# A change to a kernel

A Trainium2 kernel in raw Bass. Each change is traced through the code before it is run; then its result is given, and at the end why.

## The inputs

From the reference program:

~~~python
D_MODEL = 1024
BATCH = 1
SEQ = 512
DEPTH = 2
GRID_W = 64
CTX_LEN = 256
HEAD_DIM = 64
ROPE_BASE = 10000.0
NORM_EPS = 1e-6
NEG_INF = -1e30
F32 = jnp.float32
A_HEADS = 4
A_KV_HEADS = 2
A_GROUP = A_HEADS // A_KV_HEADS
A_WINDOW = 128
A_BLOCK = 128
B_HEADS = 4
B_QK_DIM = 64
B_V_DIM = 2 * B_QK_DIM
B_BLOCK = 128
C_HEADS = 4
C_QK_DIM = 32
C_V_DIM = 2 * C_QK_DIM
C_CHUNK = 128
A_Q = A_HEADS * HEAD_DIM
A_KV = A_KV_HEADS * HEAD_DIM
B_QK = B_HEADS * 2 * B_QK_DIM
B_V = B_HEADS * B_V_DIM
C_QK = C_HEADS * C_QK_DIM
C_V = C_HEADS * C_V_DIM
SPLIT_SIZES = (A_Q, A_KV, A_KV, B_QK, B_QK, B_V, C_QK, C_QK, C_V, C_V)
IN_WIDTH = sum(SPLIT_SIZES)
SPLIT_POINTS = tuple(int(s) for s in np.cumsum(SPLIT_SIZES)[:-1])
MIX_WIDTH = A_Q + B_V + C_V
D_FF = 2816
CONV_W = 3
N_MOD = 6
kernel_name = "hybrid_parallel_groups_diffusion_trunk"
_drawn_inputs = setup_inputs
def setup_inputs(seed: int = 0) -> dict:
    key = jax.random.key(seed)
    ks = jax.random.split(key, 20)
    nrm = lambda k, shape, s: jax.random.normal(k, shape, F32) * s
    gam = 1.0 - 2.0 ** (-5.0 - np.arange(C_HEADS))
    logit0 = jnp.asarray(np.log(gam / (1.0 - gam)).astype(np.float32))
    return {
        "x": nrm(ks[0], (BATCH, SEQ, D_MODEL), 1.0),
        "c": nrm(ks[1], (BATCH, D_MODEL), 1.0),
        "ctx": nrm(ks[2], (BATCH, CTX_LEN, D_MODEL), 1.0),
        "c_ctx": nrm(ks[3], (D_MODEL,), 1.0),
        "w_mod": nrm(ks[4], (DEPTH, D_MODEL, N_MOD * D_MODEL), D_MODEL ** -0.5),
        "b_mod": nrm(ks[5], (DEPTH, N_MOD * D_MODEL), 0.01),
        "norm1_g": 1.0 + nrm(ks[6], (DEPTH, D_MODEL), 0.01),
        "norm2_g": 1.0 + nrm(ks[7], (DEPTH, D_MODEL), 0.01),
        "w_in": nrm(ks[8], (DEPTH, D_MODEL, IN_WIDTH), D_MODEL ** -0.5),
        "w_out": nrm(ks[9], (DEPTH, MIX_WIDTH, D_MODEL), MIX_WIDTH ** -0.5),
        "attn_sink": nrm(ks[10], (DEPTH, A_HEADS), 0.5),
        "diff_lambda": nrm(ks[11], (DEPTH, 4, B_QK_DIM), 0.1),
        "diff_subln_g": 1.0 + nrm(ks[12], (DEPTH, B_V_DIM), 0.01),
        "ret_decay_logit": logit0[None, None, :] + nrm(ks[13], (DEPTH, 2, C_HEADS), 0.01),
        "w_up": nrm(ks[14], (DEPTH, D_MODEL, 2 * D_FF), D_MODEL ** -0.5),
        "conv_w": nrm(ks[15], (DEPTH, CONV_W, 2 * D_FF), CONV_W ** -0.5),
        "conv_b": nrm(ks[16], (DEPTH, 2 * D_FF), 0.01),
        "w_down": nrm(ks[17], (DEPTH, D_FF, D_MODEL), D_FF ** -0.5),
        "final_g": 1.0 + nrm(ks[18], (D_MODEL,), 0.01),
    }
def setup_inputs(seed=0):
    import zlib
    import numpy as np
    out = dict(_drawn_inputs(seed))
    spreads = {}
    factors = {'norm1_g': 7.457,
     'norm2_g': 5.979,
     'attn_sink': 8.0,
     'diff_subln_g': 22.355,
     'conv_b': 6.992,
     'final_g': 31.833}
    for name, (base, spread) in spreads.items():
        noise = np.random.default_rng([zlib.crc32(name.encode()), seed]).standard_normal(out[name].shape)
        drawn = base * np.exp(spread * noise) if base else spread * noise
        out[name] = __import__('jax').numpy.asarray(drawn.astype(out[name].dtype))
    for name, factor in factors.items():
        out[name] = (out[name] * factor).astype(out[name].dtype)
    return out
~~~

## The kernel

This version passes the check below. Parts that the changes do not touch are left out, as marked.

~~~python
from contextlib import ExitStack
import math
import numpy as np
import concourse.bass as bass
from concourse import mybir
F32 = mybir.dt.float32
F32R = mybir.dt.float32r
ACT = mybir.ActivationFunctionType
ALU = mybir.AluOpType
AXX = mybir.AxisListType.X
P = 128
D, KD8, LAT, CTX, LAYERS = 1024, 8, 512, 256, 2
TOK = LAT + CTX
EPS = 1e-6
GRID_W, ROPE_BASE = 64, 10000.0
FF, KH = 2816, 11
HD = 64
SCALE = HD ** -0.5
CQ = 32
T_KA, T_KB, T_KR, T_VA, T_GR, T_QA, T_QB, T_QR, N_IN = 0, 1, 5, 6, 13, 15, 17, 21, 22
N_KV = 13
V_A, V_B, V_C, V_G, V_W = 0, 128, 640, 896, 1152
# ... lines 23 to 26 left out
BM, N1, N2, CW, SG, SK, DZ, VL = 0, 96, 112, 128, 304, 305, 309, 319
K_ID, K_S64, K_S32, K_ONE, K_BAND, K_BD, K_KJ, K_SC, K_W = 0, 128, 256, 384, 512, 896, 1152, 1154, 1163
R_C64, R_S64, R_C32, R_S32, R_C1, R_C2, R_DP, R_DN, R_MG, R_ML, R_W = (
    0, 512, 1024, 1536, 2048, 2176, 2304, 2432, 2560, 2688, 2816)
# ... lines 31 to 92 left out
def trunk(nc, xin, cin, cbin, wk8, wk11, wmod, vin, finalg, lamin, kin, rin, out):
    base, seg_at, n, a8, a11 = {}, {}, 0, 0, 0
    for l in range(LAYERS):
        for name, cnt, k in SEGS:
            seg_at[l, name] = (n, cnt, k, a8 if k == 8 else a11)
            n += cnt
            if k == 8:
                a8 += cnt
            else:
                a11 += cnt
# ... lines 103 to 108 stand in the diff
    with stack:
        def sb(name, cols, dt=F32, rows=P):
            return stack.enter_context(nc.sbuf_tensor(name, [rows, cols], dt))
        xT = sb("xT", KD8 * TOK)[:, :].rearrange("p (k t) -> p k t", k=KD8)
        with ExitStack() as own:
            hT = own.enter_context(nc.sbuf_tensor("hT", [P, 2 * KD8 * TOK], F32R))
        with ExitStack() as own:
            vtok = own.enter_context(nc.sbuf_tensor("vtok", [P, 6 * V_W], F32))
            hm = own.enter_context(nc.sbuf_tensor("attn_scratch", [P, 2 * KD8 * TOK - 6 * V_W], F32))
        hold = sb("hT_bytes", 2 * KD8 * TOK)
        with ExitStack() as own:
            gT = own.enter_context(nc.sbuf_tensor("gT", [P, 2 * KH * TOK], F32R))
        pTt = sb("pT", N_IN * TOK)
        raw = [sb(f"raw{j}", KH * P) for j in range(2)]
        wsp = [sb(f"wsplit{j}", 2 * KH * P, F32R) for j in range(2)]
        tm = sb("tmp", 2 * TOK + 2 * D)
        mraw = [sb(f"modraw{j}", KD8 * P) for j in range(2)]
        kc = sb("consts", K_W)
# ... lines 127 to 133 left out
        qdec = sb("qdec", 256)
        mdec = sb("mdec", 512)
        kdec = sb("kdec", 8)
        gch = sb("gch", 2)
        lg = sb("lg", 20)
# ... lines 139 to 141 left out
        fsc = sb("fsc", 8)
# ... lines 143 to 148 left out
        G = [stack.enter_context(nc.psum_tensor(f"G{j}", [P, 1024], F32)) for j in range(2)]
        X0 = stack.enter_context(nc.psum_tensor("X0", [P, 1024], F32))
        X1 = stack.enter_context(nc.psum_tensor("X1", [P, 1024], F32))
        hTv = hT[:, :].rearrange("p (s k t) -> p s k t", s=2, k=KD8)
        gTv = gT[:, :].rearrange("p (s k t) -> p s k t", s=2, k=KH)
        pT = pTt[:, :].rearrange("p (k t) -> p k t", k=N_IN)
        mix = pTt[:, T_VA * TOK:T_VA * TOK + 6 * D].rearrange("p (t f) -> p t f", t=6)
        ysb = mix[:, :, 768:1024].rearrange("p n (h e) -> p n h e", h=4)
        ysq = tm[:, 0:1536].rearrange("p (n h e) -> p n h e", n=6, h=4)
# ... lines 158 to 166 stand in the diff
              for j in range(2)]
        first_mod = pTt[:, 0:16 * D].rearrange("p (m c) -> p m c", m=16)
        cb = tm[:, 2 * TOK:2 * TOK + 2 * D].rearrange("p (c k) -> p c k", c=2)
        sq, sacc = tm[:, 0:TOK], tm[:, TOK:2 * TOK]
        msv = msum[:, :].rearrange("p (m c) -> p m c", c=2)
        csv = csil[:, :].rearrange("p (k c) -> p k c", k=KD8)
        mvl = [modv[:, 96 * l:96 * l + 96].rearrange("p (m c) -> p m c", c=2) for l in range(LAYERS)]
        Avl = [Amul[:, 32 * l:32 * l + 32].rearrange("p (w k c) -> p w k c", w=2, k=KD8) for l in range(LAYERS)]
        rope = tm[:, 0:R_W]
# ... lines 176 to 181 stand in the diff
            return vec[:, l * VL + a:l * VL + a + w]
        def sem(name):
            return stack.enter_context(nc.semaphore(name))
        c_landed, v_landed, x_landed = sem("c_landed"), sem("vectors_landed"), sem("x_landed")
        ropeld = sem("rope_tables_loaded")
        w_landed = [sem(f"weights_landed{j}") for j in range(2)]
        w_hi, w_lo = sem("weights_hi"), sem("weights_lo")
        used = sem("unit_multiplied")
        ev = sem("unit_evacuated")
        m_landed = [sem(f"mod_landed{j}") for j in range(2)]
        m_first = [sem(f"first_mod_landed{j}") for j in range(8)]
        m_used = sem("mod_unit_multiplied")
# ... lines 194 to 200 left out
        vsd, hid, hlo = sem("scaled_ready"), sem("operand_hi"), sem("operand_lo")
# ... lines 202 to 205 left out
        tabs_a = sem("table_exps")
# ... lines 207 to 213 left out
        for l in range(LAYERS):
            o = Layer()
            o.rot, o.rsin, o.rcos, o.rdone = (sem(f"{x}{l}") for x in ("rot", "rope_sin", "rope_cos", "roped"))
            o.vt, o.vc = sem(f"values_turned{l}"), sem(f"values_copied{l}")
            o.tab = sem(f"tables{l}")
            o.sc = [sem(f"scores{c}_{l}") for c in range(2)]
            o.nb = [sem(f"negmax{c}_{l}") for c in range(2)]
            o.ex = [sem(f"exp{c}_{l}") for c in range(2)]
            o.es = [sem(f"sink_exp{c}_{l}") for c in range(2)]
# ... lines 223 to 230 left out
        def unit_loop(eng, l, name, body, head=0, tail=0):
            cnt = seg_at[l, name][1]
            tail += (cnt - head - tail) % 2
            for r in range(head):
                body(r, 0)
            if cnt - head - tail:
                with eng.Fori(0, (cnt - head - tail) // 2) as i:
                    body(head, i)
                    body(head + 1, i)
            for r in range(cnt - tail, cnt):
                body(r, 0)
        def flat(ap):
            return ap.rearrange("p a t -> p (a t)")
        block = stack.enter_context(nc.Block())
        @block.sync
        def _(sp):
            def weights(l, name, head=0, tail=0):
                n0, cnt, k, a0 = seg_at[l, name]
                src = wk8 if k == 8 else wk11
                def load(r, i):
                    n = n0 + r
                    if n >= 2:
                        sp.wait_ge(w_lo, 2 * i + (n - 1))
                    row = src[a0 + r] if isinstance(i, int) else flat(
                        src[bass.ds(2 * i + (a0 + r), 1)].rearrange("o p c -> p o c"))
                    sp.dma_start(raw[n % 2][:, 0:k * P], row).then_inc(w_landed[n % 2], 16)
                unit_loop(sp, l, name, load, head=2 if n0 == 0 else 0)
            def mod(m, i=0):
                if m >= 2:
                    sp.wait_ge(m_used, 2 * i + (m - 1))
                row = wmod[m + 16] if isinstance(i, int) else flat(
                    wmod[bass.ds(2 * i + (m + 16), 1)].rearrange("o p c -> p o c"))
                sp.dma_start(mraw[m % 2][:, :], row).then_inc(m_landed[m % 2], 16)
            sp.dma_start(cs[:, :], cin).then_inc(c_landed, 16)
            sp.dma_start(kc[:, :], kin).then_inc(c_landed, 16)
            sp.dma_start(cb[:, :, :].rearrange("p c k -> p (c k)"), cbin).then_inc(cb_landed, 16)
            for j in range(8):
                sp.dma_start(first_mod[:, 2 * j:2 * j + 2, :],
                             wmod[2 * j:2 * j + 2].rearrange("m p c -> p m c")).then_inc(m_first[j], 16)
                if j == 0:
                    sp.dma_start(vec[:, :], vin).then_inc(v_landed, 16)
                    sp.dma_start(fing[:, :], finalg).then_inc(v_landed, 16)
                    sp.dma_start(mraw[0][:, 0:512], lamin).then_inc(v_landed, 16)
# ... lines 274 to 319 stand in the diff
                        if hf == 0:
                            sp.wait_ge(L[0].ml, 8)
                            sp.dma_start(cb[:, :, :].rearrange("p c k -> p (c k)"), cbin).then_inc(cb_landed, 16)
                        n0, cnt, _, a0 = seg_at[l, f"up{hf}"]
                        with sp.Fori(0, cnt // 2) as i:
                            for j in range(2):
                                sp.wait_ge(w_lo, 2 * i + (n0 + j - 1))
                                sp.dma_start(raw[(n0 + j) % 2][:, 0:KD8 * P], flat(
                                    wk8[bass.ds(2 * i + (a0 + j), 1)].rearrange("o p c -> p o c"))
                                ).then_inc(w_landed[(n0 + j) % 2], 16)
                            for j in range(2):
                                mod(36 + cnt * hf + j, i)
                    else:
                        weights(l, f"up{hf}")
                    weights(l, f"down{hf}")
            for k in range(KD8):
                sp.wait_ge(fin, k + 1)
                sp.dma_start(out[:, k, :], pT[:, 8 + k, 0:LAT]).then_inc(stored, 16)
# ... lines 338 to 363 stand in the diff
                for j in range(nt):
                    if j >= 2:
                        pool.wait_ge(o.at, j - 1)
                    qj = pT[:, T_QR, j * P:(j + 1) * P]
                    nc.gpsimd.tensor_tensor(
                        tm[:, 2048 + 512 * (j % 2):2560 + 512 * (j % 2)].rearrange("p (h c) -> p h c", h=4),
                        qj.unsqueeze(1).to_broadcast([P, 4, P]),
                        kc[:, K_BD:K_BD + 256:64].unsqueeze(2).to_broadcast([P, 4, P]),
                        ALU.mult).then_inc(o.qd, 1)
                    if j >= 2:
                        pool.wait_ge(o.y, j - 1)
                    for d in range(2):
                        nc.gpsimd.tensor_tensor(tm[:, 512 + 256 * (j % 2) + P * d:][:, 0:P], qj,
                                                qdec[:, d * P:(d + 1) * P], ALU.mult).then_inc(o.qd, 1)
# ... lines 378 to 382 left out
                nc.gpsimd.tensor_tensor(yg, yg, spread(48, 64), ALU.subtract).then_inc(o.gp, 1)
                pool.wait_ge(o.gp, 1)
                nc.gpsimd.tensor_tensor(ysq[:, 0:nt], yg, yg, ALU.mult).then_inc(o.gp, 1)
# ... lines 386 to 389 left out
                nc.gpsimd.tensor_tensor(yg, yg, spread(24, 64), ALU.mult).then_inc(o.gp, 1)
                pool.wait_ge(o.gp, 4)
                nc.gpsimd.tensor_tensor(mix[:, 0:nt, 768:1024], mix[:, 0:nt, 768:1024], vt[:, 0:nt, V_G:V_G + 256],
                                        ALU.mult).then_inc(o.gp, 1)
# ... lines 394 to 398 left out
                nc.gpsimd.tensor_tensor(mb, mb, spread(0, P), ALU.mult).then_inc(o.gp, 1)
# ... lines 400 to 402 left out
        def _(act):
            def split_hi(l, name, r, i=0):
                n0, cnt, k, _ = seg_at[l, name]
                if isinstance(i, int) and r >= cnt:
                    nxt = order[order.index((l, name)) + 1:][:1]
                    if nxt:
                        split_hi(*nxt[0], r - cnt)
                    return
                n = n0 + r
                act.wait_ge(w_landed[n % 2], 16 * i + 16 * (n // 2 + 1))
                if n >= 2:
                    act.wait_ge(used, 2 * i + (n - 1))
                nc.scalar.activation(wsp[n % 2][:, 0:k * P], raw[n % 2][:, 0:k * P], ACT.Copy).then_inc(w_hi, 1)
            def splits_only(l, name):
                unit_loop(act, l, name, lambda r, i: split_hi(l, name, r + 2, i), tail=2)
            def square(ni, k, width, kk=None):
# ... lines 419 to 423 left out
                nc.scalar.activation(sq[:, 0:width], flat(xT[:, bass.ds(k, 1), 0:width]), ACT.Square).then_inc(sqd, 1)
            def squares(l, name, ni, width):
                n0 = seg_at[l, name][0]
                def body(r, i):
                    act.wait_ge(used, 2 * i + (n0 + r + 1))
                    split_hi(l, name, r + 2, i)
                    act.wait_ge(ev, 2 * i + (n0 + r + 1))
                    square(ni, r if isinstance(i, int) else 2 * i + r, width)
                unit_loop(act, l, name, body, head=2, tail=2)
            def root(ni, nt):
                nc.scalar.activation(dummy[:, ni:ni + 1], eps[:, :], ACT.Sqrt)
                act.wait_ge(ssd, ni + 1)
                nc.scalar.activation(rsd[:, 0:nt], X1[:, 0:nt], ACT.Sqrt, bias=eps[:, 0:1],
                                     scale=1.0 / D).then_inc(srt, 1)
            def operand(ni, w, gr):
                for k in range(KD8):
                    act.wait_ge(vsd, 8 * ni + k + 1)
                    for g, (a, b) in enumerate(gr):
                        ins = nc.scalar.activation(hTv[:, 0, k, a:b], tm[:, (k % 2) * TOK + a:(k % 2) * TOK + b],
                                                   ACT.Identity, bias=mvl[ni // 2][:, 24 * w + k, g:g + 1])
                    ins.then_inc(hid, 1)
# ... lines 445 to 449 left out
            for k in range(KD8):
                square(0, k, TOK)
            act.wait_ge(start_v, 3)
            nc.scalar.activation(cst[:, 20:40], cst[:, 0:20], ACT.Exp, scale=-1.0).then_inc(start_a, 1)
            nc.scalar.activation(cst[:, 44:48], cst[:, 40:44], ACT.Exp).then_inc(start_a, 1)
            act.wait_ge(start_v, 4)
            nc.scalar.activation(cst[:, 50:70], cst[:, 70:90], ACT.Ln).then_inc(start_a, 1)
            for l in range(LAYERS):
                o = L[l]
                root(2 * l, 6)
                if l == 0:
# ... lines 461 to 496 stand in the diff
                    act.wait_ge(o.y, j + 1)
                    nc.scalar.activation(mix[:, j, 768:1024], G[1][:, 512 * (j % 2):512 * (j % 2) + 256],
                                         ACT.Copy).then_inc(o.yc, 1)
                steps = attention_steps(l)
                groups, ends = turn_groups(steps)
                def copy_out(t):
                    s, c, _, w, col = groups[t]
# ... lines 504 to 508 left out
                    if kind == "B":
                        if t:
                            act.wait_ge(o.oe, t)
                        first = nc.scalar.activation(tm[:, 2944:2944 + P], X1[:, 0:P], ACT.Square,
                                                     scale=inv, accum_out=ssb[:, 4 * q + h:4 * q + h + 1])
                    first.then_inc(o.oe, 1)
                for s in range(len(steps) + 1):
# ... lines 516 to 528 left out
                    if s >= 1:
                        for t in range(ends[s - 2] if s >= 2 else 0, ends[s - 1]):
# ... lines 531 to 534 left out
                            nc.scalar.activation(WT[t % 2][:, 0:nk], X0[:, 0:nk], ACT.Copy).then_inc(o.te, 1)
# ... lines 536 to 538 left out
                for i, f in enumerate(FMT):
                    act.wait_ge(o.mt, i + 1)
                    nc.scalar.activation(hTv[:, 0, f, 0:nt * P], (X0, X1)[i % 2][:, 0:nt * P], ACT.Copy,
                                         scale=fsc[:, f:f + 1]).then_inc(o.mh, 1)
# ... lines 543 to 581 left out
        def _(dve):
            chain = [0]
            def link(ins):
                chain[0] += 1
                ins.then_inc(dv, 1)
                dve.wait_ge(dv, chain[0])
# ... lines 588 to 629 left out
            def mod(row, tile, n, done, before):
                for c in range(n):
                    if before is not None and c == 0:
                        dve.wait_ge(*before)
                    ins = nc.vector.scalar_tensor_tensor(
                        (X0, X1)[c][:, :], row, 1.0, cb[:, c, :], ALU.mult, ALU.mult,
                        accum_out=msv[:, bass.ds(tile, 1), c:c + 1].rearrange("p a c -> p (a c)"))
                ins.then_inc(done, 1)
# ... lines 638 to 682 left out
            nc.vector.tensor_scalar(cst[:, 70:90], cst[:, 20:40], 1.0, None, ALU.add).then_inc(start_v, 1)
            lam_init = [0.8 - 0.6 * math.exp(-0.3 * l) for l in range(LAYERS)]
# ... lines 685 to 690 left out
            for l in range(LAYERS):
# ... lines 692 to 699 left out
                operand(2 * l, 0, [(0, LAT), (LAT, TOK)])
                if l == 0:
                    ring_mod(0, 0, 2)
                    ring_mod(1, 0, 2)
                    with dve.Fori(0, 17) as i:
                        ring_mod(2, i, 2)
                        ring_mod(3, i, 2)
# ... lines 707 to 743 stand in the diff
                        link(nc.vector.tensor_tensor(dst, src, kc[:, K_BD:K_BD + 256], ALU.mult))
                        nc.vector.scalar_tensor_tensor(states[:, d, to, :], states[:, d, prev, :], gch[:, d:d + 1],
# ... lines 746 to 752 stand in the diff
                    if j >= 2:
                        dve.wait_ge(o.y, j - 1)
                    nc.vector.tensor_tensor(tm[:, 1024 + 512 * (j % 2):1536 + 512 * (j % 2)],
                                            X0[:, 512 * (j % 2):512 * (j % 2) + 512], mdec[:, :],
                                            ALU.mult).then_inc(o.ad, 1)
                steps = attention_steps(l)
                groups, ends = turn_groups(steps)
                windowed = [sum(st[0] == "A" for st in steps[:s + 1]) for s in range(len(steps))]
                last_b = max(s for s, st in enumerate(steps) if st[0] == "B")
                for s in range(len(steps) + 1):
                    if s >= 1:
                        kind, h, q, spans, keys = steps[s - 1]
                        p, nk, m = (s - 1) % 2, P * len(keys), 2 * (s - 1)
                        if kind == "B":
# ... lines 767 to 771 left out
                            nc.vector.scalar_tensor_tensor(Pb[p][0][:, 0:nk], Pb[p][1][:, 0:nk], ES[:, m:m + 1],
                                                           Pb[p][0][:, 0:nk], ALU.mult, ALU.add).then_inc(o.wr, 1)
# ... lines 774 to 861 left out
        def _(pe):
            def norm(ni, nt):
                pe.wait_ge(sqa, 7 * ni + 7)
                for t in range(nt):
                    ins = nc.tensor.matmul(X1[:, t:t + 1], sacc[:, t * P:(t + 1) * P], ones[:, 0:1],
                                           start=True, stop=True)
                ins.then_inc(ssd, 1)
                pe.wait_ge(dgd, ni + 1)
                for a, b in ((0, LAT), (LAT, TOK))[:1 if nt == 4 else 2]:
                    ins = nc.tensor.matmul(X0[:, a:b], ones, dg[:, a:b], start=True, stop=True)
                ins.then_inc(rbd, 1)
            def multiply(l, name, r, i, rhs, gate=None, ks=None):
                n0, cnt, k, _ = seg_at[l, name]
                n = n0 + r
                pe.wait_ge(w_lo, 2 * i + (n + 1))
                if n >= 2:
                    pe.wait_ge(ev, 2 * i + (n - 1))
                gr = groups_of(l, name)
                ks = ks or list(range(k))
                for kn, kk in enumerate(ks):
                    if gate:
                        pe.wait_ge(gate[0], gate[1] + kn + 1)
                    for pi, (ws, xs) in enumerate(((0, 0), (0, 1), (1, 0))):
                        for a, b in gr:
                            ins = nc.tensor.matmul(G[n % 2][:, a:b], Wv[n % 2][ws][:, kk, :], rhs[:, xs, kk, a:b],
                                                   start=(kn == 0 and pi == 0), stop=(kn == k - 1 and pi == 2))
                ins.then_inc(used, 1)
            def segment(l, name, rhs, gate=None, ks=None):
                unit_loop(pe, l, name, lambda r, i: multiply(
                    l, name, r, i, rhs, gate if r == 0 and isinstance(i, int) else None, ks),
                    head=2 if gate else 0)
            pe.wait_ge(c_ready, 1)
            for j in range(8):
                pe.wait_ge(m_first[j], 16)
                wj = first_mod[:, 2 * j, :].rearrange("p (k m) -> p k m", k=KD8)
                for k in range(KD8):
                    ins = nc.tensor.matmul(G[0][:, 2 * j:2 * j + 2], wj[:, k, :], csv[:, k, :],
                                           start=(k == 0), stop=(k == KD8 - 1))
            ins.then_inc(m_pe, 1)
            for l in range(LAYERS):
                o = L[l]
# ... lines 903 to 936 stand in the diff
                    pe.wait_ge(o.qd, 3 * j + 1)
                    nc.tensor.matmul(X0[:, 512 * (j % 2):512 * (j % 2) + 512], pT[:, T_KR, j * P:(j + 1) * P],
                                     tm[:, 2048 + 512 * (j % 2):2560 + 512 * (j % 2)],
                                     start=True, stop=True).then_inc(o.at, 1)
                ret_scores(0)
                for j in range(nt):
# ... lines 943 to 946 left out
                    y = G[1][:, 512 * (j % 2):512 * (j % 2) + 256]
# ... lines 948 to 953 left out
                    for h in range(4):
                        ins = nc.tensor.matmul(y[:, 64 * h:64 * h + 64], tm[:, 1024 + 512 * (j % 2) + h * P:][:, 0:P],
                                               vt[:, j, V_C + 64 * h:V_C + 64 * h + 64], start=False, stop=(h == 3))
                    ins.then_inc(o.y, 1)
                steps = attention_steps(l)
                groups, ends = turn_groups(steps)
                def mix_values(t):
                    s, c, vcol, w, _ = groups[t]
                    keys = steps[s][4]
                    pe.wait_ge(o.te, t + 1)
                    if t >= 1:
                        pe.wait_ge(o.oe, t)
                    for i, kt in enumerate(keys):
                        ins = nc.tensor.matmul(X1[:, 0:w], WT[t % 2][:, i * P:(i + 1) * P], vt[:, kt, vcol:vcol + w],
# ... lines 968 to 973 stand in the diff
                        for c in range(2):
                            if s >= 1:
                                pe.wait_ge(o.ex[c], s)
                            b0 = HD * (c if kind == "B" else h)
                            tq, tk = (T_QB + h, T_KB + h) if kind == "B" else (T_QA + c, T_KA)
                            for sc0, k0, w, band in spans:
                                ins = nc.tensor.matmul(G[c][:, sc0:sc0 + w], pT[b0:b0 + HD, tq, q * P:(q + 1) * P],
                                                       pT[b0:b0 + HD, tk, k0:k0 + w], start=True, stop=band is None)
                                if band is not None:
                                    ins = nc.tensor.matmul(G[c][:, sc0:sc0 + w], ident, kc[:, band:band + w],
                                                           start=False, stop=True)
                            ins.then_inc(o.sc[c], 1)
                    if s >= 1:
                        for t in range(ends[s - 2] if s >= 2 else 0, ends[s - 1]):
                            _, c, _, _, _ = groups[t]
# ... lines 989 to 994 left out
                            for i in range(len(steps[s - 1][4])):
                                ins = nc.tensor.transpose(X0[:, i * P:(i + 1) * P],
                                                          Pb[(s - 1) % 2][c][:, i * P:(i + 1) * P], ident)
                            ins.then_inc(o.tr, 1)
# ... lines 999 to 1002 left out
                for i, f in enumerate(FMT):
# ... lines 1004 to 1007 left out
                    for t in range(nt):
                        ins = nc.tensor.transpose((X0, X1)[i % 2][:, t * P:(t + 1) * P], mix[:, t, f * P:(f + 1) * P], ident)
                    ins.then_inc(o.mt, 1)
                segment(l, "out", hTv, (o.ml, 0), FMT)
                norm(2 * l + 1, nt)
                for hf in range(2):
                    segment(l, f"up{hf}", hTv, (hlo, 16 * l + 8) if hf == 0 else None)
                    segment(l, f"down{hf}", gTv, (glo, (2 * l + hf) * KH))
# ... lines 1016 to 1021 stand in the diff
for _i in range(5):
    STATE_CHAIN.append((0, _F[_i], _F[_i + 1], _F[_i] if _i else None))
    STATE_CHAIN.append((1, _B[_i], _B[_i + 1], _B[_i] if _i else None))
def kernel(**inputs):
    import numpy as _np
    import concourse.bacc as _bacc
# ... lines 1028 to 1064 left out
    kin, rin = constants()
# ... lines 1066 to 1079 left out
~~~

## The check

Each version is built for the chip and then run in the instruction-level simulator with its race detector on. The run must end, and the outputs must be finite and agree with the reference within bounds. A version can fail by a data race, a semaphore race, a deadlock, NaN or inf, wrong values, a read of memory that it has not written, or a refusal by the build. The simulator fills memory that was never written with NaN and refuses most reads of bytes that still belong to an earlier tile.

## Change 1, to the kernel above

~~~diff
--- before.py
+++ after.py
@@ -103,6 +103,8 @@
     seg_end = {key: v[0] + v[1] for key, v in seg_at.items()}
     def groups_of(l, name):
         return [(0, LAT), (LAT, TOK)] if l == 0 or name == "in_kv" else [(0, LAT)]
+    def in_sbuf(l, t):
+        return seg_at[l, "in_kv"][0] + t + 1
     def tiles_of(l):
         return 6 if l == 0 else 4
     stack = ExitStack()
@@ -158,9 +160,9 @@
         vt = vtok[:, :].rearrange("p (t f) -> p t f", t=6)
         Pb = [[hm[:, (2 * p + c) * TOK:(2 * p + c + 1) * TOK] for c in range(2)] for p in range(2)]
         WT = [hm[:, (4 + p) * TOK:(5 + p) * TOK] for p in range(2)]
-        ropeA = [hm[:, j * LAT:(j + 1) * LAT] for j in range(2)]
-        ropeB = [hm[:, (2 + j) * LAT:(3 + j) * LAT] for j in range(2)]
-        dexp = hm[:, 2048:3072].rearrange("p (e c) -> p e c", e=8)
+        ropeA = [mraw[0][:, j * LAT:(j + 1) * LAT] for j in range(2)]
+        ropeB = [mraw[1][:, j * LAT:(j + 1) * LAT] for j in range(2)]
+        dback = tm[:, R_W:R_W + 512]
         states = hm[:, 0:3072].rearrange("p (d n e) -> p d n e", d=2, n=6)
         kdk = hm[:, 3072:4608].rearrange("p (d n e) -> p d n e", d=2, n=6)
         Wv = [[wsp[j][:, s * KH * P:(s + 1) * KH * P].rearrange("p (k m) -> p k m", k=KH) for s in range(2)]
@@ -176,6 +178,8 @@
         ident, ones = kc[:, K_ID:K_ID + P], kc[:, K_ONE:K_ONE + P]
         dg = pTt[:, (N_IN - 1) * TOK:N_IN * TOK]
         NB, LS, RC, ES = (sm[:, 72 * j:72 * j + 72] for j in range(4))
+        def value_bank(i):
+            return G[i] if i < 2 else (X1, G[0])[i % 2]
         order = [(l, name) for l in range(LAYERS) for name, _, _ in SEGS]
         FMT = [2, 3, 4, 5, 6, 7, 0, 1]
         def vecs(l, a, w):
@@ -274,46 +278,45 @@
                 if j == 4:
                     sp.dma_start(flat(xT), xin).then_inc(x_landed, 16)
             for l in range(LAYERS):
+                n0, cnt, _, a0 = seg_at[l, "in_kv"]
                 if l == 0:
-                    for name, per in (("in_kv", 4), ("in_q", 4)):
-                        n0, cnt, _, a0 = seg_at[l, name]
-                        m0 = 0 if name == "in_kv" else 20
-                        head = 2 if n0 == 0 else 0
-                        pairs = (cnt - head) // 2
-                        for r in range(head):
-                            sp.dma_start(raw[r][:, 0:KD8 * P], wk8[a0 + r]).then_inc(w_landed[r], 16)
-                        if name == "in_kv":
+                    for r in range(4):
+                        if r == 2:
                             sp.wait_ge(start_v, 3)
                             for m in range(4):
                                 mod(m)
-                            m0, pairs = 4, pairs - 1
-                            for r in (2, 3):
-                                sp.wait_ge(w_lo, r - 1)
-                                sp.dma_start(raw[r % 2][:, 0:KD8 * P], wk8[a0 + r]).then_inc(w_landed[r % 2], 16)
-                            head = 4
-                        with sp.Fori(0, pairs) as i:
-                            for j in range(2):
-                                n = n0 + head + j
-                                sp.wait_ge(w_lo, 2 * i + (n - 1))
-                                sp.dma_start(raw[n % 2][:, 0:KD8 * P], flat(
-                                    wk8[bass.ds(2 * i + (a0 + head + j), 1)].rearrange("o p c -> p o c"))
-                                ).then_inc(w_landed[n % 2], 16)
-                            for j in range(per):
-                                sp.wait_ge(m_used, per * i + (m0 + j - 1))
-                                sp.dma_start(mraw[j % 2][:, :], flat(
-                                    wmod[bass.ds(per * i + (m0 + j + 16), 1)].rearrange("o p c -> p o c"))
-                                ).then_inc(m_landed[j % 2], 16)
-                        n = n0 + cnt - 1
-                        sp.wait_ge(w_lo, n - 1)
-                        sp.dma_start(raw[n % 2][:, 0:KD8 * P], wk8[a0 + cnt - 1]).then_inc(w_landed[n % 2], 16)
-                        if name == "in_kv":
-                            assert m0 + per * pairs == 20
-                    sp.wait_ge(m_used, 36)
+                        if r >= 2:
+                            sp.wait_ge(w_lo, r - 1)
+                        sp.dma_start(raw[r % 2][:, 0:KD8 * P], wk8[a0 + r]).then_inc(w_landed[r % 2], 16)
+                    with sp.Fori(0, (cnt - 5) // 2) as i:
+                        for j in range(2):
+                            sp.wait_ge(w_lo, 2 * i + (j + 3))
+                            sp.dma_start(raw[j][:, 0:KD8 * P], flat(
+                                wk8[bass.ds(2 * i + (a0 + 4 + j), 1)].rearrange("o p c -> p o c"))
+                            ).then_inc(w_landed[j], 16)
+                        for j in range(6):
+                            sp.wait_ge(m_used, 6 * i + (j + 3))
+                            sp.dma_start(mraw[j % 2][:, :], flat(
+                                wmod[bass.ds(6 * i + (j + 20), 1)].rearrange("o p c -> p o c"))
+                            ).then_inc(m_landed[j % 2], 16)
+                    sp.wait_ge(w_lo, cnt - 2)
+                    sp.dma_start(raw[(cnt - 1) % 2][:, 0:KD8 * P], wk8[a0 + cnt - 1]).then_inc(
+                        w_landed[(cnt - 1) % 2], 16)
                 else:
                     weights(l, "in_kv")
-                    weights(l, "in_q")
-                sp.wait_ge(hlo, 16 * l + 8)
-                sp.dma_start(rope, rin).then_inc(ropeld, 16)
+                n0, cnt, _, a0 = seg_at[l, "in_q"]
+                for r in range(cnt):
+                    n = n0 + r
+                    if r == (6 if l == 0 else 0):
+                        if l == 0:
+                            sp.wait_ge(m_used, 36)
+                        sp.wait_ge(hlo, 16 * l + 8)
+                        sp.dma_start(rope, rin).then_inc(ropeld, 16)
+                    sp.wait_ge(w_lo, n - 1)
+                    sp.dma_start(raw[n % 2][:, 0:KD8 * P], wk8[a0 + r]).then_inc(w_landed[n % 2], 16)
+                    if l == 0 and r < 4:
+                        mod(28 + 2 * r)
+                        mod(29 + 2 * r)
                 weights(l, "out")
                 for hf in range(2):
                     if l == 0:
@@ -338,26 +341,32 @@
             sp.wait_ge(stored, 16 * KD8)
         @block.gpsimd
         def _(pool):
+            def residue(l, name, r, i):
+                n0, cnt, k, _ = seg_at[l, name]
+                j = (n0 + r) % 2
+                pool.wait_ge(w_hi, 2 * i + (n0 + r + 1))
+                nc.gpsimd.tensor_tensor(wsp[j][:, KH * P:KH * P + k * P], raw[j][:, 0:k * P],
+                                        wsp[j][:, 0:k * P].bitcast(F32), ALU.subtract).then_inc(w_lo, 1)
             def residues(l, name):
-                n0, cnt, k, _ = seg_at[l, name]
-                def lo(r, i):
-                    j = (n0 + r) % 2
-                    pool.wait_ge(w_hi, 2 * i + (n0 + r + 1))
-                    nc.gpsimd.tensor_tensor(wsp[j][:, KH * P:KH * P + k * P], raw[j][:, 0:k * P],
-                                            wsp[j][:, 0:k * P].bitcast(F32), ALU.subtract).then_inc(w_lo, 1)
-                unit_loop(pool, l, name, lo)
+                unit_loop(pool, l, name, lambda r, i: residue(l, name, r, i))
             for l in range(LAYERS):
                 o = L[l]
                 residues(l, "in_kv")
-                residues(l, "in_q")
-                pool.wait_ge(ev, seg_end[l, "in_q"])
-                pool.wait_ge(ropeld, 16 * (l + 1))
-                for i, (t, w) in enumerate(ROPED):
+                def rotate(i):
+                    t, w = ROPED[i]
+                    pool.wait_ge(ev, in_sbuf(l, t))
+                    pool.wait_ge(ropeld, 16 * (l + 1))
                     if i >= 2:
                         pool.wait_ge(o.rdone, i - 1)
                     c = R_C64 if w == HD else R_C32
                     nc.gpsimd.tensor_tensor(ropeB[i % 2], pT[:, t, 0:LAT], rope[:, c:c + LAT],
                                             ALU.mult).then_inc(o.rcos, 1)
+                for r in range(N_IN - N_KV):
+                    residue(l, "in_q", r, 0)
+                    for i in ROTARY_AT[l].get(r - 1, []):
+                        rotate(i)
+                for i in ROTARY_AT[l][8]:
+                    rotate(i)
                 nt = tiles_of(l)
                 pool.wait_ge(o.rdone, len(ROPED))
                 pool.wait_ge(o.tab, 1)
@@ -461,36 +470,37 @@
                     split_hi(0, "in_kv", 0)
                     split_hi(0, "in_kv", 1)
                 operand(2 * l, 0, [(0, LAT), (LAT, TOK)])
-                for name in ("in_kv", "in_q"):
-                    n0, cnt, k, _ = seg_at[l, name]
+                def project(name, r, i):
+                    n0 = seg_at[l, name][0]
+                    width = groups_of(l, name)[-1][1]
                     t0 = 0 if name == "in_kv" else N_KV
-                    width = groups_of(l, name)[-1][1]
-                    def project(r, i):
-                        act.wait_ge(used, 2 * i + (n0 + r + 1))
-                        nc.scalar.activation(flat(pT[:, bass.ds(2 * i + (t0 + r), 1), 0:width]),
-                                             G[(n0 + r) % 2][:, 0:width], ACT.Copy,
-                                             scale=kc[:, bass.ds(2 * i + (K_SC + r), 1)] if t0 else 1.0
-                                             ).then_inc(ev, 1)
-                        split_hi(l, name, r + 2, i)
-                    unit_loop(act, l, name, project, tail=2)
-                act.wait_ge(ropeld, 16 * (l + 1))
+                    act.wait_ge(used, 2 * i + (n0 + r + 1))
+                    nc.scalar.activation(flat(pT[:, bass.ds(2 * i + (t0 + r), 1), 0:width]),
+                                         G[(n0 + r) % 2][:, 0:width], ACT.Copy,
+                                         scale=kc[:, K_SC + r:K_SC + r + 1] if t0 else 1.0).then_inc(ev, 1)
+                    split_hi(l, name, r + 2, i)
+                unit_loop(act, l, "in_kv", lambda r, i: project("in_kv", r, i), tail=2)
+                for r in range(N_IN - N_KV):
+                    project("in_q", r, 0)
+                    if r == (6 if l == 0 else 3):
+                        act.wait_ge(ropeld, 16 * (l + 1))
+                        for d, c in ((0, R_C1), (1, R_C2)):
+                            nc.scalar.activation(qdec[:, d * P:(d + 1) * P], rope[:, c:c + P], ACT.Exp,
+                                                 scale=lg[:, 10 * l + 8 + d:10 * l + 9 + d]).then_inc(tabs_a, 1)
+                            nc.scalar.activation(kdec[:, 4 * d:4 * d + 4], lg[:, 10 * l + 4 * d:10 * l + 4 * d + 4],
+                                                 ACT.Exp, scale=kc[:, K_KJ + d:K_KJ + d + 1]).then_inc(tabs_a, 1)
+                        nc.scalar.activation(gch[:, :], lg[:, 10 * l + 8:10 * l + 10], ACT.Exp,
+                                             scale=float(P)).then_inc(tabs_a, 1)
+                        for h in range(4):
+                            for dst, d, c in ((mdec, 0, R_DP), (dback, 1, R_DN)):
+                                nc.scalar.activation(dst[:, h * P:(h + 1) * P], rope[:, c:c + P], ACT.Exp,
+                                                     scale=lg[:, 10 * l + 4 * d + h:][:, 0:1]).then_inc(tabs_a, 1)
                 act.wait_ge(used, seg_end[l, "in_q"])
-                for d, c in ((0, R_C1), (1, R_C2)):
-                    nc.scalar.activation(qdec[:, d * P:(d + 1) * P], rope[:, c:c + P], ACT.Exp,
-                                         scale=lg[:, 10 * l + 8 + d:10 * l + 9 + d]).then_inc(tabs_a, 1)
-                    nc.scalar.activation(kdec[:, 4 * d:4 * d + 4], lg[:, 10 * l + 4 * d:10 * l + 4 * d + 4], ACT.Exp,
-                                         scale=kc[:, K_KJ + d:K_KJ + d + 1]).then_inc(tabs_a, 1)
-                nc.scalar.activation(gch[:, :], lg[:, 10 * l + 8:10 * l + 10], ACT.Exp,
-                                     scale=float(P)).then_inc(tabs_a, 1)
-                for h in range(4):
-                    for d, c in ((0, R_DP), (1, R_DN)):
-                        nc.scalar.activation(dexp[:, 2 * h + d, :], rope[:, c:c + P], ACT.Exp,
-                                             scale=lg[:, 10 * l + 4 * d + h:][:, 0:1]).then_inc(tabs_a, 1)
-                for v in range(9):
+                for i, v in enumerate(VALUE_ORDER):
                     nt = 6 if v < 7 else tiles_of(l)
-                    act.wait_ge(o.vt, v + 1)
+                    act.wait_ge(o.vt, i + 1)
                     nc.scalar.activation(vt[:, 0:nt, v * P:(v + 1) * P],
-                                         G[v % 2][:, 0:nt * P].rearrange("p (t c) -> p t c", t=nt),
+                                         value_bank(i)[:, 0:nt * P].rearrange("p (t c) -> p t c", t=nt),
                                          ACT.Copy if v < 7 else ACT.Silu).then_inc(o.vc, 1)
                 nt = tiles_of(l)
                 for j in range(nt):
@@ -707,37 +717,41 @@
                     dve.wait_ge(m_used, 36)
                     modulation(0, msv[:, 16:MODS], 16, MODS)
                     scales(0, 1, 2)
-                for i, (t, w) in enumerate(ROPED):
-                    if i == 0:
-                        dve.wait_ge(ropeld, 16 * (l + 1))
-                    dve.wait_ge(o.rot, i + 1)
-                    if i >= 2:
-                        dve.wait_ge(o.rdone, i - 1)
-                    c = R_S64 if w == HD else R_S32
-                    nc.vector.tensor_tensor(ropeA[i % 2], X0[:, 512 * (i % 2):512 * (i % 2) + LAT], rope[:, c:c + LAT],
-                                            ALU.mult).then_inc(o.rsin, 1)
-                    dve.wait_ge(o.rsin, i + 1)
-                    dve.wait_ge(o.rcos, i + 1)
-                    nc.vector.tensor_tensor(pT[:, t, 0:LAT], ropeA[i % 2], ropeB[i % 2], ALU.add).then_inc(o.rdone, 1)
-                dve.wait_ge(tabs_a, 13 * (l + 1))
-                link(nc.vector.tensor_scalar(kdec[:, :], kdec[:, :], CQ ** -0.5, None, ALU.mult))
-                for h in range(4):
-                    md = mdec[:, h * P:(h + 1) * P]
-                    link(nc.vector.tensor_tensor(md, dexp[:, 2 * h, :], rope[:, R_MG:R_MG + P], ALU.mult))
-                    link(nc.vector.tensor_tensor(dexp[:, 2 * h + 1, :], dexp[:, 2 * h + 1, :],
-                                                 rope[:, R_ML:R_ML + P], ALU.mult))
-                    link(nc.vector.tensor_tensor(md, md, dexp[:, 2 * h + 1, :], ALU.add))
-                link(nc.vector.memset(fsc[:, :], 1.0))
-                nc.vector.tensor_scalar(fsc[:, 2:6], vecs(l, SG, 1).to_broadcast([P, 4]),
-                                        1.0 - lam_init[l], None, ALU.mult).then_inc(o.tab, 1)
+                dve.wait_ge(ropeld, 16 * (l + 1))
+                for r in range(N_IN - N_KV):
+                    for i in ROTARY_AT[l].get(r, []):
+                        t, w = ROPED[i]
+                        dve.wait_ge(o.rot, i + 1)
+                        if i >= 2:
+                            dve.wait_ge(o.rdone, i - 1)
+                        c = R_S64 if w == HD else R_S32
+                        nc.vector.tensor_tensor(ropeA[i % 2], X0[:, 512 * (i % 2):512 * (i % 2) + LAT],
+                                                rope[:, c:c + LAT], ALU.mult).then_inc(o.rsin, 1)
+                        dve.wait_ge(o.rsin, i + 1)
+                        dve.wait_ge(o.rcos, i + 1)
+                        nc.vector.tensor_tensor(pT[:, t, 0:LAT], ropeA[i % 2], ropeB[i % 2],
+                                                ALU.add).then_inc(o.rdone, 1)
+                    if r == 7:
+                        dve.wait_ge(tabs_a, 13 * (l + 1))
+                        link(nc.vector.tensor_scalar(kdec[:, :], kdec[:, :], CQ ** -0.5, None, ALU.mult))
+                        for md, c in ((mdec, R_MG), (dback, R_ML)):
+                            mv = md[:, :].rearrange("p (h c) -> p h c", h=4)
+                            link(nc.vector.tensor_tensor(mv, mv, rope[:, c:c + P].unsqueeze(1).to_broadcast([P, 4, P]),
+                                                         ALU.mult))
+                        link(nc.vector.tensor_tensor(mdec[:, :], mdec[:, :], dback, ALU.add))
+                        link(nc.vector.memset(fsc[:, :], 1.0))
+                        nc.vector.tensor_scalar(fsc[:, 2:6], vecs(l, SG, 1).to_broadcast([P, 4]),
+                                                1.0 - lam_init[l], None, ALU.mult).then_inc(o.tab, 1)
                 dve.wait_ge(o.kt, 1)
                 for d in range(2):
                     kb = kdec[:, 4 * d:4 * d + 4].unsqueeze(1).unsqueeze(3).to_broadcast([P, 6, 4, CQ])
                     nc.vector.tensor_tensor(kdk[:, d].rearrange("p n (h e) -> p n h e", h=4),
-                                            G[0][:, 0:TOK].rearrange("p (n h e) -> p n h e", n=6, h=4),
+                                            X1[:, 0:TOK].rearrange("p (n h e) -> p n h e", n=6, h=4),
                                             kb, ALU.mult).then_inc(o.kd, 1)
                 for i, (d, n, to, prev) in enumerate(STATE_CHAIN):
                     dve.wait_ge(o.kv, i + 1)
+                    if i >= 2:
+                        dve.wait_ge(o.st, i - 1)
                     dst = states[:, d, to, :] if prev is None else tm[:, 256 * (i % 2):256 * (i % 2) + 256]
                     src = (G[1] if i % 4 < 2 else X0)[:, 512 * (i % 2):512 * (i % 2) + 256]
                     if prev is not None:
@@ -746,7 +760,6 @@
                                                        dst, ALU.mult, ALU.add).then_inc(o.st, 1)
                     else:
                         nc.vector.tensor_tensor(dst, src, kc[:, K_BD:K_BD + 256], ALU.mult).then_inc(o.st, 1)
-                    dve.wait_ge(o.st, i + 1)
                 nt = tiles_of(l)
                 for j in range(nt):
                     dve.wait_ge(o.at, j + 1)
@@ -903,34 +916,47 @@
                 nt = tiles_of(l)
                 norm(2 * l, 6)
                 segment(l, "in_kv", hTv, (hlo, 16 * l))
-                segment(l, "in_q", hTv)
+                for r in range(N_IN - N_KV):
+                    multiply(l, "in_q", r, 0, hTv)
+                    for i in ROTARY_AT[l].get(r, []):
+                        t, w = ROPED[i]
+                        pe.wait_ge(ev, in_sbuf(l, t))
+                        if i >= 2:
+                            pe.wait_ge(o.rsin, i - 1)
+                        elif l == 0:
+                            pe.wait_ge(m_used, 36)
+                        sw = K_S64 if w == HD else K_S32
+                        nc.tensor.matmul(X0[:, 512 * (i % 2):512 * (i % 2) + LAT], kc[:, sw:sw + P], pT[:, t, 0:LAT],
+                                         start=True, stop=True).then_inc(o.rot, 1)
+                def turn_values(i):
+                    v = VALUE_ORDER[i]
+                    if i == 2:
+                        pe.wait_ge(o.kd, 2)
+                    if i >= 3:
+                        pe.wait_ge(o.vc, i - 2 if i > 3 else 1)
+                    for t in range(6 if v < 7 else nt):
+                        ins = nc.tensor.transpose(value_bank(i)[:, t * P:(t + 1) * P],
+                                                  pT[:, T_VA + v, t * P:(t + 1) * P], ident)
+                    ins.then_inc(o.vt, 1)
                 pe.wait_ge(ev, seg_end[l, "in_q"])
-                for i in range(len(ROPED)):
-                    t, w = ROPED[i]
-                    if i >= 2:
-                        pe.wait_ge(o.rsin, i - 1)
-                    sw = K_S64 if w == HD else K_S32
-                    nc.tensor.matmul(X0[:, 512 * (i % 2):512 * (i % 2) + LAT], kc[:, sw:sw + P], pT[:, t, 0:LAT],
-                                     start=True, stop=True).then_inc(o.rot, 1)
-                    if i < 9:
-                        if i >= 2:
-                            pe.wait_ge(o.vc, i - 1)
-                        for t in range(6 if i < 7 else nt):
-                            ins = nc.tensor.transpose(G[i % 2][:, t * P:(t + 1) * P], pT[:, T_VA + i, t * P:(t + 1) * P],
-                                                      ident)
-                        ins.then_inc(o.vt, 1)
-                pe.wait_ge(o.rdone, len(ROPED))
-                pe.wait_ge(o.vc, 9)
+                pe.wait_ge(o.rdone, 6)
                 for n in range(6):
-                    ins = nc.tensor.transpose(G[0][:, n * P:(n + 1) * P], pT[:, T_KR, n * P:(n + 1) * P], ident)
+                    ins = nc.tensor.transpose(X1[:, n * P:(n + 1) * P], pT[:, T_KR, n * P:(n + 1) * P], ident)
                 ins.then_inc(o.kt, 1)
+                turn_values(0)
+                turn_values(1)
                 pe.wait_ge(o.kd, 2)
+                pe.wait_ge(o.vc, 2)
+                pe.wait_ge(o.rsin, len(ROPED))
                 for i, (d, n, to, prev) in enumerate(STATE_CHAIN):
                     if i >= 4:
                         pe.wait_ge(o.st, i - 3)
                     nc.tensor.matmul((G[1] if i % 4 < 2 else X0)[:, 512 * (i % 2):512 * (i % 2) + 256],
                                      kdk[:, d, n, :], vt[:, n, V_C:V_C + 256], start=True, stop=True).then_inc(o.kv, 1)
+                    if i + 2 < len(VALUE_ORDER):
+                        turn_values(i + 2)
                 pe.wait_ge(o.st, len(STATE_CHAIN))
+                pe.wait_ge(o.rdone, len(ROPED))
                 def ret_scores(j):
                     if j >= 2:
                         pe.wait_ge(o.ad, j - 1)
@@ -968,6 +994,7 @@
                                                start=(i == 0), stop=(i == len(keys) - 1))
                     ins.then_inc(o.pv, 1)
                 pe.wait_ge(o.yc, nt)
+                pe.wait_ge(o.vc, len(VALUE_ORDER))
                 for s in range(len(steps) + 1):
                     if s < len(steps):
                         kind, h, q, spans, keys = steps[s]
@@ -1016,6 +1043,9 @@
             norm(4, 4)
 ROPED = ([(T_KA, HD)] + [(T_KB + h, HD) for h in range(4)] + [(T_KR, CQ)]
          + [(T_QA, HD), (T_QA + 1, HD)] + [(T_QB + h, HD) for h in range(4)] + [(T_QR, CQ)])
+ROTARY_AT = [{4: [0, 1, 2], 5: [3, 4, 5], 6: [6, 7], 7: [8, 9], 8: [10, 11, 12]},
+             {1: [0, 1], 2: [2, 3], 3: [4, 5], 4: [6], 5: [7], 6: [8], 7: [9], 8: [10, 11, 12]}]
+VALUE_ORDER = [5, 6, 0, 1, 2, 3, 4, 7, 8]
 ATTN_SCALED = (T_QA, T_QA + 1, T_QB, T_QB + 1, T_QB + 2, T_QB + 3)
 _F, _B = [4, 5, 0, 1, 2, 3], [5, 4, 3, 2, 1, 0]
 STATE_CHAIN = []
~~~

### Trace

1. Hunks, in order.
 - `in_sbuf(l, t)`: the value of `ev` at which tile t of pT is evacuated.
 - `ropeA`/`ropeB` move from hm to `mraw[0]`/`mraw[1]`; `dexp` becomes `dback = tm[:, 2816:3328]` plus mdec in place.
 - `value_bank(i)`: G[0], G[1], then X1 for even i and G[0] for odd i.
 - SP: weight and mod order in layer 0; the rope DMA moves inside in_q (r = 6 or r = 0).
 - Pool: `residue`/`rotate` interleaved by `ROTARY_AT`.
 - ACT: `project` unrolled for in_q, table exps after r = 6 or 3, value copies in `VALUE_ORDER`.
 - DVE: rotations and tables by r, kdk read from X1, state chain waits `o.st` at i - 1 instead of i + 1.
 - PE: rotations inside in_q, `turn_values` interleaved with the state chain, new waits on rdone, rsin, vc.
 - Constants `ROTARY_AT`, `VALUE_ORDER`.

2. SP mod counts. Four come from `mod(m)`. The loop runs (13-5)/2 = 4 trips of six, so m = 4..27. In_q r = 0..3 issues 28..35. The total is 36. In the loop m = 6i + j + 4, the wait is 6i + j + 3 = m - 1 and the row is m + 16, so the count agrees with `mod`. Weight loads cover units 0..3, 4..11 and 12. Trip 0, j = 0 waits `w_lo` 3 for unit 4, as n - 1 requires; the last trip loads 10 and 11 after 9 and 10.

3. Do the new scratch regions collide? `mraw[j]` has 1024 columns, exactly two LAT buffers. In layer 0 the rope DMA waits `m_used` 36, and pool and DVE wait `ropeld` before rotation, so all mod reads are over. In layer 1 the rope DMA waits `hlo` 24, reached only after DVE has finished the layer 0 mods. tm has 3584 columns; dback ends at 3328. It overlays cb, whose reads are closed by the same `m_used` 36. Pool's later writes to tm[2048:3072] wait `o.tab`, which follows the linked add reading dback. These close.

4. Can the layer 0 interleaving hang? After in_q unit r = 4, PE waits `m_used` 36. SP has issued mod 35 at r = 3 without needing PE beyond earlier units. PE's i = 2 waits `o.rsin` 1, which needs `ropeld`.
 - SP at r = 5 waits `w_lo` 17 (pool through r = 3), and then issues the rope.
 - SP's r = 6 weight load waits `w_lo` 18 (r = 4). Pool meets residues 4 and 5 before `rotate(0)`.
 - Residue 5 needs ACT's split in `project(r=3)`, which needs `used` 17, already reached.
 - PE r = 5 needs `w_lo` 19, from residue 5. Pool then does residue 6, whose split is in `project(4)` and needs `used` 18. Its rotations 3..5 follow.

5. The end of in_q in layer 0. PE r = 7 issues i = 8, 9 (ev 18, 19). Pool handles them after residue 8, whose split is in `project(6)`, before the exps. For r = 8, i = 12 needs ev 22. `project(7)` first splits out unit 0, whose load needs only `w_lo` 21. No cycle appears. Exps per layer: 4 + 1 + 8 = 13, which matches `tabs_a`. Layer 1 places the rope at r = 0 and uses the same chains; rotation pair i = 0, 1 needs tiles 0 and 1 only.

6. Rotation banks. `X0[:, 512 * (i % 2)...]` is rewritten at i only after `o.rsin` i - 1, so product i - 2 has been read. i = 0 and 1 in layer 0 wait `m_used` 36, since the mod reductions write X0 and X1. The in-place write of pT waits both `rot` (through rsin) and `rcos`. Closed.

7. hT aliasing. vtok and hm share bytes with hT. ACT waits `used` at seg_end of in_q before value copies, and DVE writes kdk only after `o.kt`, which a PE transpose issued after all in_q matmuls raises. The Trainium skill (TensorE: Matmul & The Clock Gate) states that matmuls start and complete in program order. Closed.

8. State chain on DVE. `if i >= 2: dve.wait_ge(o.st, i - 1)` means entries 0..i-2 are done. The two directions alternate, so the previous state of entry i was written at entry i - 2, and from i = 4 the scratch tm slot i % 2 was last used there too. At i = 2 the wait is 1, at i = 9 it is 8. PE reuses a state bank every four entries and waits `o.st` i - 3, which covers i - 4. These counts suffice.

9. Value turning, first trips. `turn_values(0)` writes G[0] (v = 5), `turn_values(1)` writes G[1] (v = 6). PE then waits `o.vc` 2, so V_C columns 640:896 are in vt before the chain and G[1] is free. After chain entry 0, `turn_values(2)` waits `o.kd` 2 and writes X1, whose reader was DVE. After entry 1, `turn_values(3)` waits `o.vc` 1 and writes G[0], last read by ACT copy 0. Both are covered.

10. Next trip, i = 4. `value_bank(4)` is `(X1, G[0])[0]` = X1, the same banks that index 2 filled. The question is whether ACT has read them. The wait is `pe.wait_ge(o.vc, i - 2 if i > 3 else 1)`, hence `vc >= 2`. ACT raises vc once per copy in order, so vc = 2 says copies 0 and 1 are done. Copy 2, `value_bank(2)[:, 0:nt * P]` from X1, raises vc to 3. PE already satisfied `vc >= 2` before the chain, so this wait adds nothing.

11. Could another wait order it? Between `turn_values(2)` and `turn_values(4)` PE issues chain entries 1 and 2 and `turn_values(3)`. Entries 1 and 2 have no `o.st` wait (i < 4), `turn_values(3)` asks vc 1. Even later, `o.st` is raised by DVE, which in the chain waits only kv, its own st and its own `dv`, never ACT's copies. Nothing ties PE to copy 2. ACT waits `o.vt` 3 before reading, which orders only the opposite direction.

12. Later trips. i = 5 writes G[0], needs copy 3 (vc 4), asks 3. i = 6 needs vc 5, asks 4. i = 8 needs vc 7, asks 6. Each asks one too few. Such an overlap is also a same-bank conflict: X1[0:768] spans both banks, and the Trainium skill (PSUM) makes a TensorE write beside a ScalarE read in one bank and quadrant a collision. ACT's 768-element copy alone is modelled at (172 + 768)/1.2, about 780 ns, so PE being ahead is realistic.

13. Remaining places. All nine values are turned (entries 0..6 give indices 2..8). `o.rdone` 13 precedes ret_scores, which read T_QR. `o.vc` 9 precedes attention, whose G[0] and X1 use is thereby safe. Those late waits do not repair the earlier overwrite.

14. Weighing. Interleaving, aliasing and state dependencies hold. The fault is the distance in `turn_values`: with two alternating banks the reuse needs `vc >= i - 1`, and the code asks `i - 2`. It is missing on every schedule, first in layer 0 at i = 4. The expected report is an unordered PE write against an ACT read of X1; corrupted values would follow only as a consequence.

Verdict before the run: it fails with a data race (chance of passing: 4 in 100).

### Result

The version failed with a data race.

~~~text
PsumBankConflict: PSUM bank conflict (core 0): Activation READ(X1) and the earlier PE WRITE(X1) both use PSUM bank 6, partitions 0-31, and nothing orders them: the earlier instruction is PE instruction #1178 and engine Activation is only synchronized with PE instructions through #1166.
Prior Instruction I-6313 :  PE Matmult out=[dt.float32@X1_set+384:[[1024, 128], [1, 128]]] in=[dt.float32@consts_set:[[1163, 128], [1, 128]], dt.float32@pT_set+6528:[[16896, 128], [1, 128]]] start_tensor_calc=True stop_tensor_calc=True is_transpose=True tile_size=(128, 128) tile_position=(0, 0) 
Current Instruction I-1198 : ACT Activation wait:S[values_turned0]>=3 out=[dt.float32@vtok_set:[[6912, 128], [1152, 6], [1, 128]]] in=[dt.float32@X1_set:[[1024, 128], [1, 768]], 0, 1, 0] func=ActivationFunctionType.Copy  update:S[values_copied0]++1
~~~

## Trying a fix

Step 10 found it. PE #1178 writes X1 column 384 from pT column 6528, which is tile 8, so `turn_values(4)` at t = 3. It has waited only `values_copied0` 2, while ACT's copy 2, released at `values_turned0` 3, still reads X1. Reuse must wait for copy i - 2, count i - 1.

~~~diff
--- before.py
+++ after.py
@@ -934,5 +934,5 @@
                         pe.wait_ge(o.kd, 2)
                     if i >= 3:
-                        pe.wait_ge(o.vc, i - 2 if i > 3 else 1)
+                        pe.wait_ge(o.vc, i - 1 if i > 3 else 1)
                     for t in range(6 if v < 7 else nt):
                         ins = nc.tensor.transpose(value_bank(i)[:, t * P:(t + 1) * P],
~~~

Indices 4 to 8 now wait for counts 3 to 7, each the copy that last read that bank; index 3 keeps count 1, for copy 0 of G[0]. No cycle arises: copy i - 2 needs only the turn of index i - 2, already issued. The late waits for 9 copies stay valid. The remaining risk is a second fault in the rotary interleaving or the reused scratch, which the early stop could have hidden, notably in layer 1. Chance of passing: 86 in 100.

The patched version passed the check.

The run confirms that asking for one copy more removes the conflict, and that no second fault shows in the simulator, layer 1 included; the patched version was not run on a chip. The patch cures the fault. It gives up only the unsafe overlap of a turn with the copy still reading its bank, and keeps the interleaving of value turns with the state chain.

## Why change 1 failed

From index 4 on, with two alternating bank sets, index i reuses the banks of index i - 2, and ACT's copy of that index raises `o.vc` to i - 1. The changed line asked for i - 2. The rule comes from the code's wait arithmetic. Before the change the transposes alternated `G[i % 2]` and waited `o.vc` at i - 1 from i = 2, which is this count.

The Trainium skill (PSUM) adds that a TensorE write beside a ScalarE read in one bank and quadrant at the same time raises `PSUM_COLLISION`, and that the colliding read mostly gets wrong data. A chip that overlaps the two would be harmed, and even without overlap an early PE write replaces values before they are copied (not run).

The trace in hindsight. The trace's forecast was right by the right cause. Step 10 decided it, and step 11 showed that no other wait ties PE to that copy. Step 12's later shortfalls recount correctly, and the same line of the patched version removes them all.

Step 13 is false in "ret_scores, which read T_QR": the printed matmul reads `pT[:, T_KR, ...]` and the `tm` copy that Pool makes from T_QR.

The passing run bears out the interleaving of steps 4, 5 and 8 for the simulator only. Step 3's claim that `hlo` 24 follows DVE's layer 0 mods rests partly on left-out DVE lines.

To carry over. When a loop over rotating buffers is given a new order, compute for each index which earlier index last used the buffer, and check that the writer has waited, there or earlier, for at least the count that this index's reader raises (here its index plus one), or is ordered after that reader in another way.
